# A change to a kernel

A Trainium2 kernel in raw Bass. Each change is traced through the code before it is run; then its result is given, and at the end why.

## The inputs

From the reference program:

~~~python
D_MODEL = 1024
BATCH = 1
SEQ = 256
DEPTH = 2
N_META = 16
N_A_LAYERS = DEPTH // 2
N_B_LAYERS = DEPTH - N_A_LAYERS
POOL_WINDOWS = (2, 4, 8, 16)
POOL_GROUP = D_MODEL // len(POOL_WINDOWS)
SB_HEADS = 16
SB_HEAD_DIM = D_MODEL // SB_HEADS
Q_BLOCK = 128
PEER_HEADS = 8
PEER_N_KEYS = 128
PEER_N_EXPERTS = PEER_N_KEYS * PEER_N_KEYS
PEER_TOPK = 16
PEER_QUERY_DIM = 256
PEER_HALF = PEER_QUERY_DIM // 2
PEER_CHUNK = 16
EPS = 1e-6
DEPTH_2 = 1
MEM_LEN = 256
MOBA_HEADS = 8
MOBA_HEAD_DIM = 64
MOBA_BLOCK = 256
MOBA_TOPK = 3
MOBA_Q_CHUNK = 32
RET_HEADS = 4
RET_QK_DIM = 128
RET_V_DIM = 128
RET_CHUNK = 128
ROPE_BASE = 10000.0
MEM_HEADS = 4
MEM_HEAD_DIM = 128
REL_BUCKETS = 32
REL_MAX_DIST = 2048
D_FF = 2816
CONV_WIDTH = 3
NEG_INF = -1e30
MOBA_W = MOBA_HEADS * MOBA_HEAD_DIM
RET_QK_W = RET_HEADS * RET_QK_DIM
RET_V_W = RET_HEADS * RET_V_DIM
MEM_W = MEM_HEADS * MEM_HEAD_DIM
IN_SPLIT_AT = tuple(int(s) for s in np.cumsum(IN_SIZES)[:-1])
D_IN = int(sum(IN_SIZES))
def setup_inputs(seed=0):
    out = dict(first_inputs(seed))
    for name, value in second_inputs(seed + 1).items():
        if name != "x":
            out[name + "_2"] = value
    return out
def setup_inputs(seed=0):
    import zlib
    import numpy as np
    out = dict(_drawn_inputs(seed))
    spreads = {}
    factors = {'kv_norm': 2.816,
     'k_norm': 5.648,
     'q_norm': 5.212,
     'g_mix_2': 4.879,
     'ret_gn_gain_2': 8.0,
     'g_mem_2': 8.0,
     'g_ffn_2': 14.77,
     'conv_b_2': 15.024,
     'g_final_2': 8.096,
     'rel_bias_2': 3.389}
    for name, (base, spread) in spreads.items():
        noise = np.random.default_rng([zlib.crc32(name.encode()), seed]).standard_normal(out[name].shape)
        drawn = base * np.exp(spread * noise) if base else spread * noise
        out[name] = jnp.asarray(drawn.astype(out[name].dtype))
    for name, factor in factors.items():
        out[name] = (out[name] * factor).astype(out[name].dtype)
    return out
~~~

## The kernel

This version passes the check below. Parts that the changes do not touch are left out, as marked.

~~~python
from contextlib import ExitStack
import numpy as np
import concourse.bass as bass
from concourse import mybir
D = 1024
SEQ = 256
META = 16
LTOK = SEQ + META
DC = D // 128
EPS = 1e-6
NEG = -1e30
EXPERTS = 128 * 128
PEER_H = 8
TOPK = 16
DFF = 2816
FFC = DFF // 128
RET_DK = 128
R = 6
# ... lines 19 to 24 stand in the diff
UNITS = [("pool", 2), ("wq", 16), ("keys", 2),
         ("kA", 8), ("vA", 8), ("qA", 8), ("oA", 8), ("wqA", 16), ("keysA", 2),
         ("kB", 8), ("vB", 8), ("qB", 8), ("oB", 8), ("wqB", 16), ("keysB", 2),
         ("in_T", 20), ("in_v", 12), ("mem_k", 4), ("mem_v", 4), ("in_z", 24),
         ("br", 12), ("out", 8), ("up", 44), ("down", 22)]
N_UNITS = sum(n for _, n in UNITS)
N_RING = N_UNITS - 6
FRONT = ["vA", "kA", "qA", "oA", "wqA", "vB", "kB", "qB", "oB", "wqB"]
PARTS = {"qa": ("in_T", 0, 4), "ka": ("in_T", 4, 4), "qr": ("in_T", 8, 4), "kr": ("in_T", 12, 4), "qm": ("in_T", 16, 4),
         "va": ("in_v", 0, 4), "vr": ("in_v", 4, 4), "gr": ("in_v", 8, 4)}
ORDER = ["pool", "wq"] + FRONT + ["mem_k", "mem_v", "vr", "gr", "va", "qr", "kr", "qa", "ka", "qm",
                                          "in_z", "br", "out", "up", "down"]
SIDE = dict(mem=3, memT=6, mem_k=9, mem_v=22, trev=36, n2=42, n2T=46, x=49, flip=56)
AHEAD = 6
AHEAD_AT = (62, 70, 78, 86, 94, 102)
PLAN_PE = [dict(kv=5, v=7, k=19, q=31, qe=36, kt=38, qt=41, stick=43, o=68, oe=72, f1=76, wq=77, wqe=82, qr=83, sc=85,
                wq2=85, wqe2=90, qr2=91, sc2=93),
           dict(kv=5, v=7, k=12, q=17, qe=22, kt=24, qt=27, stick=29, o=67, oe=71, f1=75, wq=76, wqe=81, qr=82, sc=84,
                wq2=84, wqe2=89, qr2=90, sc2=92)]
PLAN_DVE = [dict(kv=4, xT=6, kd=33, kn=35, qd=38, qn=40, stick=44, o=69, f1=74, topk=87, topk2=107, end=126),
            dict(kv=4, xT=6, kd=18, kn=20, qd=24, qn=26, stick=30, o=68, f1=73, topk=86, topk2=106, end=126)]
PLAN_ACT = [dict(kv=4, v=20, k=32, ks=34, kt=40, q=38, qs=39, qt=42, stick=44, o=69, f1=74, wq=80, wqe=83, sc=86, wq2=88,
                 wqe2=91, sc2=94, topk=87, topk2=107, end=126),
            dict(kv=4, v=13, k=18, ks=19, kt=26, q=24, qs=25, qt=28, stick=30, o=68, f1=73, wq=79, wqe=82, sc=85, wq2=87,
                 wqe2=90, sc2=93, topk=86, topk2=106, end=126)]
ACT_FROM = 86
PICKS = [(0, 0, 0, 1), (0, 0, 1, 1), (0, 0, 2, 2), (0, 0, 4, 2), (0, 0, 6, 2), (0, 2, 0, 1), (0, 1, 0, 4), (0, 1, 4, 4),
         (1, 0, 0, 4), (1, 0, 4, 4), (1, 1, 0, 4), (1, 1, 4, 4)]
PICK_AT = {(0, 1): (4, 12), (0, 2): (17, 27), (0, 4): (33, 45), (0, 6): (49, 59), (2, 0): (58, 66), (1, 0): (66, 92), (1, 4): (92, 118)}
HEAD_AT = {2: 0, 3: 7, 4: 15, 5: 23, 6: 31, 7: 39}
WARM = 34
def pick_steps(H):
# ... lines 57 to 84 left out
def program(nc, xin, metain, units, cols, cst, cs2, poolm, bc_rows, peer_u, peer_v, mem, rel, out):
# ... lines 86 to 94 left out
    with ctx:
# ... lines 96 to 98 left out
        def S(name):
            if name not in sems:
                sems[name] = ctx.enter_context(nc.semaphore(name))
            return sems[name]
# ... lines 103 to 131 left out
        a2 = sb("a2", [128, A2W])
        late = sb("late", [128, 4096])
        free2 = [0]
        def take2(n, at=None):
            if at is None:
                at = free2[0]
                free2[0] += n
            assert at + n <= A2W, (at, n)
            return a2[:, at:at + n]
        tv = take2(256)
        tif = take2(256)
        bv = take2(128)
        sel_a = take2(128)
        sel_b = take2(128)
        ia = take2(128)
        ib = take2(128)
        gates = [take2(128) for _ in range(3)]
        gm = take2(8)
        gs = take2(8)
        SMALL = free2[0]
        s_m = take2(256)
        hnm = take2(1024)
        qT0 = take2(4 * LTOK).rearrange("p (j t) -> p j t", t=LTOK)
        s_meta = take2(2048)
        s_sb0 = [take2(2048), take2(2048)]
        oh0 = take2(2048)
        ti = sb("ti", [128, 256], u32)
        bp = sb("bp", [128, 128], u32)
        pab = sb("pab", [128, 2, 128], u32)
        eidx = sb("eidx", [128, 3, 128], u32)
        dots = sb("dots", [128, 8])
        gel = sb("gel", [128, 8])
        diag = sb("diag", [128, ND, 128])
        cgt = sb("cgt", [128, 8])
        acc = sb("acc", [128, D])
        firsts = sb("firsts", [128, 16])
        pos_b = sb("pos_b", [128, 128])
        cga = sb("cga", [128, 8])
        eps = sb("eps", [128, 1])
        poolP = a1[:, 0:4 * 3 * LTOK].rearrange("p (g s t) -> p g s t", g=4, s=3)
        bcP = a1[:, 4096:5120]
        free2[0] = SMALL
        kT = take2(DC * 384).rearrange("p (c t) -> p c t", t=384)
        vk = take2(3 * D).rearrange("p (s d) -> p s d", d=D)
        LATE = free2[0]
        qT1 = take2(16 * 128).rearrange("p (j t) -> p j t", t=128)
        s_sb1 = take2(2048)
        oh1 = take2(2048)
# ... lines 180 to 190 stand in the diff
        tsb = sb("tsb", [128, 32])
        bcG = late[:, 2688:3200]
        oh2 = late[:, 3200:3712]
        def cs2_(name, a=0, n=128):
            at = CS2[name] + a
            if name in ("flip", "bucket", "future"):
                at -= CS2["flip"] if name == "flip" else CS2["bucket"] - 128
                return early[:, at:at + n]
            at -= 0 if name == "swap" else 128
            return late[:, at:at + n]
        qkT = a1[:, 0:5120].rearrange("p (j t) -> p j t", t=SEQ)
        yL = r1[:, 0:5120].rearrange("p (j t) -> p j t", t=SEQ)
        vtok = a1[:, 5120:8192].rearrange("p (k t d) -> p k t d", k=3, t=2)
        yH = r1[:, 8192:11264].rearrange("p (k c t) -> p k c t", k=3, c=4)
        aH, aL = [r1[:, o:o + FFC * SEQ].rearrange("p (j t) -> p j t", t=SEQ) for o in (0, FFC * SEQ)]
        WH = 3
        free2[0] = SMALL
        xH, xL = [r2[:, o:o + 2048].rearrange("p (c t) -> p c t", t=SEQ) for o in (SMALL, SMALL + 2048)]
        take2(4096)
        w_hi = [r2[:, SMALL + 4096 + i * 1024:SMALL + 5120 + i * 1024] for i in range(WH)]
        take2(WH * 1024)
        biasT = take2(8 * 256).rearrange("p (h y) -> p h y", y=256)
        pw_at = free2[0]
        pw = take2(2048).rearrange("p (b n) -> p b n", b=2)
        spare = take2(1024)
        mrg = [a2[:, 0:1024], spare]
        memx = pw
        up_cv = a2[:, pw_at:pw_at + 1024].rearrange("p (b k t) -> p b k t", b=2, k=2)
        aT = a2[:, pw_at + 1024:pw_at + 1536].rearrange("p (b t) -> p b t", b=2)
        kmT = h[:, 2, :].rearrange("p (j t) -> p j t", t=SEQ)
        vmem = hn[:, 2, :].rearrange("p (t d) -> p t d", t=2)
        keys1 = [h[:, 2, :], hn[:, 2, :]]
# ... lines 223 to 226 left out
        ps = ctx.enter_context(nc.psum_tensor("ps", [128, 8, 512], fp32))
        trev_d = nc.dram_tensor("trev_scratch", [8, 384], fp32, kind="Internal").ap()
# ... lines 229 to 241 left out
        assert sorted(in_dram + apart) == list(range(N_UNITS))
        assert len(in_dram) == N_RING
# ... lines 244 to 246 left out
        for m, place in enumerate([late[:, 2048:3072], late[:, 3072:4096], acc[:, :], a2[:, A2W - 1024:A2W]]):
# ... lines 248 to 250 left out
        assert ring_no[U0["wqA"]] % 2 == ring_no[U0["wqB"]] % 2 == R % 2 == 0
        def weights(n, m=1):
            if n in KEPT:
                return kept[:, KEPT[n]:KEPT[n] + m, :]
            if n in early_at:
                return early_at[n].unsqueeze(1)
            return wring[:, ring_no[n] % R:ring_no[n] % R + m, :]
        def loaded(n):
            if n in KEPT:
                return S("kept"), 16 * len(set(KEPT.values()))
# ... lines 261 to 279 left out
        def in_stick(n):
            plan = PLAN_DVE[(n - 16) // SLOTS - 1]
            return n >= 16 + SLOTS and plan["stick"] <= (n - 16) % SLOTS < plan["o"]
# ... lines 283 to 299 left out
        def _(sp):
# ... lines 301 to 306 left out
            for n in range(N_RING):
# ... lines 308 to 333 left out
                if n in KEPT:
                    if n < U0["wqB"]:
                        sp.wait_ge(S("sc0_pe"), PEER_H + 1)
                        sp.dma_start(weights(n)[:, 0, :], units[in_dram[n], :, :]).then_inc(S("kept"), 16)
# ... lines 338 to 350 left out
            def to(self, n):
                for k in range(self.n, min(int(n) - self.lag, SLOTS)):
                    self.slot(k)
                    self.n = k + 1
# ... lines 355 to 392 left out
        def _(pe):
            owed = {}
            def claim(*banks):
                for b in banks:
                    if b in owed:
                        pe.wait_ge(*owed.pop(b))
            def owe(sem, val, *banks):
                for b in banks:
                    owed[b] = (S(sem), val)
            unit_n = [0]
            def unit():
# ... lines 404 to 406 left out
                return weights(n)[:, 0, :]
            def used(ins):
                ins.then_inc(S("w_used"), 1)
            def transposes(tag, src, tiles, chunks=DC, tb=6):
                for n, t in enumerate(tiles):
                    P = TILES[t][1]
                    pe.wait_ge(S("x_ready"), AT[tag][2] + n + 1)
                    claim(tb, tb + 1)
# ... lines 415 to 419 left out
            def tokens_out(lhs, tiles, chunks, reader, b0=0, first=0, between=None):
                for n, t in enumerate(tiles):
                    claim(b0 + 2 * n, b0 + 2 * n + 1)
# ... lines 423 to 434 left out
            def cols_out(J, N, reader, banks, first=0, between=None, c0=0, x=xT):
                for j in range(J):
                    w = unit()
                    b = banks[j % len(banks)]
                    claim(b)
# ... lines 440 to 467 left out
            def mix(t, halves=(0, 1)):
                c0, P = TILES[t]
                for u in halves:
                    claim(2 * t + u)
# ... lines 472 to 483 left out
            def sums_begin(P, b=6):
                claim(b, b + 1)
                for j in range(2):
                    nc.tensor.matmul(ps[0:P, b + j, :], zb[:, 0:P], zb[:, :], start=True, stop=False)
            def keep_warm(n, b):
                claim(b)
                for _ in range(n):
                    nc.tensor.matmul(ps[:, b, :], zb[:, 0:128], zb[:, :], start=True, stop=True)
            def turn_half(tag, t, tb, a, ready, done):
                claim(tb + a)
# ... lines 494 to 529 left out
            def head_scores(hd, tiles):
                for t in tiles:
                    c0, P = TILES[t]
                    b, o = ((2, 0), (2, 256), (3, 0))[t]
                    if t != 1:
                        claim(b)
# ... lines 536 to 543 left out
            def head_unit(j):
                w = unit()
                claim(j % 2)
# ... lines 547 to 558 left out
            claim(0, 1)
# ... lines 560 to 595 left out
            def front(i, bg):
# ... lines 597 to 599 left out
                plan = PLAN_PE[i]
                def at(stage, j=0, J=1, end=None):
                    a = plan[stage]
                    bg.to(a + ((plan[end] if end else a) - a) * j / J)
                def pair():
# ... lines 605 to 607 left out
                    return weights(n, 2)
                def tok_turned(src, P, sem, val, done, reader, first, b=2):
                    pe.wait_ge(S(sem), val)
                    claim(b, b + 1)
# ... lines 612 to 616 left out
                def query_turned(b):
                    claim(b)
# ... lines 619 to 623 left out
                def query_half(hf, stage, end, turn_at, score_at):
                    for m in range(4):
                        b = 2 * hf + m // 2
                        w = pair()
                        if m % 2 == 0:
                            claim(b)
# ... lines 630 to 634 left out
                            owe("q1_raw", 4 * i + b + 1, b)
                        if m == 2:
                            query_turned(2 * hf)
                        at(stage, m + 1, 4, end)
                    at(turn_at)
                    query_turned(2 * hf + 1)
                    at(score_at)
                    pe.wait_ge(S("q1_ev"), 4 * i + 2 * hf + 2)
                    pe.wait_ge(S("ld_k"), 64)
                    claim(2 * hf, 2 * hf + 1)
                    for j in range(8 * hf, 8 * hf + 8):
                        last = nc.tensor.matmul(ps[:, j // 4, (j % 4) * 128:(j % 4 + 1) * 128], qT1[:, j, :],
                                                keys1[j // 8][:, (j % 8) * 128:(j % 8 + 1) * 128], start=True, stop=True)
                    last.then_inc(S("sc1_pe"), 1)
                    owe("sc1_ev", 2 * i + hf + 1, 2 * hf, 2 * hf + 1)
                hT = lambda t: hn[0:TILES[t][1], t, :]
                at("kv")
                transposes("kv" + X, hT, kvt, tb=2)
                at("v")
                pe.wait_ge(S("turned_out"), AT["kv" + X][3] + len(kvt))
                x_kv = lambda c, c0, P: xT[:, c, (128 if P == META else c0):(128 if P == META else c0) + P]
                tokens_out(x_kv, kvt, DC, "v_ev", first=2 * i, between=lambda c: at("v", c, DC, "k"))
                tokens_out(x_kv, kvt, DC, "k_raw", b0=2 * i, first=2 * i, between=lambda c: at("k", c, DC, "q"))
                tokens_out(lambda c, c0, P: xTq[:, c, :], [i], DC, "q_raw", first=i,
                           between=lambda c: at("q", c, DC, "qe"))
                at("kt")
                for n, t in enumerate(kvt):
                    tok_turned(kq_tok[n], TILES[t][1], "k_tok", 2 * i + n + 1, "kt_pe", "k_norm", 2 * i + n + 1,
                               (2, 0)[n])
                at("qt")
                tok_turned(kq_tok[2], 128, "q_tok", i + 1, "qt_pe", "q_norm", i + 1)
                at("stick")
# ... lines 667 to 675 stand in the diff
                transposes("f1" + X, hT, [i], tb=2)
                at("wq")
                pe.wait_ge(S("turned_out"), AT["f1" + X][3] + 1)
                query_half(0, "wq", "wqe", "qr", "sc")
                at("wq2")
                query_half(1, "wq2", "wqe2", "qr2", "sc2")
                bg.to(SLOTS + LAG)
            def stick(i, tick):
                kt = [0, 2] if i == 0 else [0, 1, 2]
                nk = len(kt)
                ones, tri = cc("ones", 128), cc("tri", 128)
                def z(p):
                    n = 8 * i + p
                    claim(0, 1)
                    for r in range(2):
                        rows = slice(64 * r, 64 * r + 64)
                        for a, k in enumerate(kt):
                            last = nc.tensor.matmul(ps[:, r, a * 128:(a + 1) * 128], kT[rows, p, k * 128:(k + 1) * 128],
                                                    qhT[rows, p, :], start=True, stop=True)
                    last.then_inc(S("z_pe"), 1)
# ... lines 696 to 704 stand in the diff
                        last = nc.tensor.matmul(out_, tri, sp_[:, :, a, :], start=True, stop=not later)
                        for b in later:
                            last = nc.tensor.matmul(out_, ones, sp_[:, :, b, :], start=False, stop=b == later[-1])
                    last.then_inc(S("c_pe"), 1)
# ... lines 709 to 735 stand in the diff
            (_, a_base), (_, b_base) = gathers(1)
            sums_begin(128)
            front(1, beside(a_base))
            sums_end(0, 4)
            def split_unit():
                n = unit_n[0]
                unit()
                pe.wait_ge(S("w_low"), n - SPLIT0 + 1)
                return high(n), low(n)
            def by_parts(dst, x, w, start, stop):
                for m, (a, b) in enumerate([(x[0], w[0]), (x[0], w[1]), (x[1], w[0])]):
                    last = nc.tensor.matmul(dst, a, b, start=start and m == 0, stop=stop and m == 2)
                return last
            def split_cols_unit(b, xs, second=None):
                wh, wl = split_unit()
                claim(b)
                for c in range(DC):
                    if c == 4 and second:
                        pe.wait_ge(S("x_low"), second)
                    e = slice(c * 128, (c + 1) * 128)
                    last = by_parts(ps[:, b, 0:SEQ], (wh[:, e], wl[:, e]), [x[:, c, :] for x in xs],
                                    c == 0, c == DC - 1)
                used(last)
            def split_halves_unit(u, b0):
                if u == 0:
                    claim(b0, b0 + 1)
                wh, wl = split_unit()
                for c in range(2):
                    e = slice(c * 512, (c + 1) * 512)
                    for t in range(2):
                        last = by_parts(ps[:, b0 + t, :], [x[:, 2 * u + c, t * 128:t * 128 + 128] for x in (xH, xL)],
                                        (wh[:, e], wl[:, e]), u + c == 0, u + c == 4)
                used(last)
            def split_tokens_unit(lhs, c, chunks, b0):
                if c == 0:
                    claim(b0, b0 + 1, b0 + 2, b0 + 3)
# ... lines 772 to 780 left out
            def turn(src, t, b0, chunks, sem):
                claim(*range(b0, b0 + chunks // 4))
# ... lines 783 to 786 left out
            claim(6, 7)
# ... lines 788 to 796 left out
            claim(2, 3)
# ... lines 798 to 808 left out
            claim(0)
# ... lines 810 to 816 left out
            claim(0, 1, 2, 3)
# ... lines 818 to 827 left out
            def ahead(i, t):
# ... lines 829 to 834 left out
                if u == 0:
                    claim(b0 + t)
# ... lines 837 to 859 left out
            def swap(j):
# ... lines 861 to 863 left out
                claim(b)
# ... lines 865 to 867 left out
            def ret_scores(hd):
                b = 4 + hd % 2
                pe.wait_ge(S("rot"), 4 + hd + 1)
                claim(b)
# ... lines 872 to 875 left out
            def ret_values():
                pe.wait_ge(S("vr_ev"), 2)
                pe.wait_ge(S("rs_sb"), 4)
                claim(6, 7)
# ... lines 880 to 887 left out
            def soft_s(n):
                b = n % 2
                claim(b)
# ... lines 891 to 902 left out
            def soft_t(n):
# ... lines 904 to 906 left out
                claim(b)
# ... lines 908 to 915 left out
            def soft_o(n):
# ... lines 917 to 919 left out
                claim(b)
# ... lines 921 to 962 left out
            for k, after in enumerate([("y_low", 8), ("yr_low", 2), ("y_low", 12)]):
                pe.wait_ge(S(after[0]), after[1])
# ... lines 965 to 988 left out
        def _(act):
# ... lines 990 to 1001 left out
            def t_out(tag, tiles, dst, scale=1.0, tb=6):
                for n, t in enumerate(tiles):
                    c0, P = TILES[t]
                    act.wait_ge(S("turned"), AT[tag][3] + n + 1)
                    nc.scalar.activation(dst(c0, P), ps2(tb).rearrange("p (c n) -> p c n", n=128)[:, :, 0:P],
                                         ACT.Copy, scale=scale).then_inc(S("turned_out"), 1)
            def tokens_ev(units_done, tiles, dst, sem, func=ACT.Copy, b0=0):
# ... lines 1009 to 1018 left out
            for c in range(DC):
                act.wait_ge(S("pool_pe"), c + 1)
                nc.scalar.activation(xT[:, c, :], ps[:, c, 0:LTOK], ACT.Copy, scale=gcol("mix0", c))\
# ... lines 1022 to 1026 left out
            def coef(t, k, n):
                c, p = slice(k % 8, k % 8 + 1), pe_slots[n]
                act.wait_ge(S("gelu"), n + 1)
                nc.scalar.activation(cga[:, c], gel[:, c], ACT.Copy, scale=gates[t][:, k:k + 1]).then_inc(S("cga"), 1)
                act.wait_ge(S("cga"), act_slots[n + 1])
                unit_mat, W = (cc("sel", 16), 16) if t == 2 else (ident, 128)
                if p >= ND:
                    act.wait_ge(S("vsum"), p + 1 - ND)
                nc.scalar.activation(diag[:, p % ND, 0:W], unit_mat, ACT.Copy, scale=cga[:, c]).then_inc(S("diag_a"), 1)
# ... lines 1036 to 1044 left out
            def x_row(t):
                nc.scalar.activation(ps2(4), hT(t), ACT.Copy).then_inc(S("x_row"), 1)
            def y_out(t, m):
                act.wait_ge(S("y_pe"), m)
                nc.scalar.activation(hh(t), ps2(META_BANK if t == 2 else 6, TILES[t][1]), ACT.Copy).then_inc(S("y"), 1)
# ... lines 1050 to 1060 left out
            def q_out(a, b, hd):
                nc.scalar.activation(qT0[:, 2 * hd % 4:2 * hd % 4 + 2, a:b], ps[:, 0:2, a:b], ACT.Copy)\
                    .then_inc(S("q0_ev"), 1)
            def scores_out(hd, tiles):
                e = slice(256 * hd, 256 * hd + 256)
                for t in tiles:
                    if t == 2:
                        nc.scalar.activation(s_meta[0:META, e], ps[0:META, 3, 0:256], ACT.Copy).then_inc(S("scM"), 1)
                        act.wait_ge(S("scM"), hd + 1)
                        act.dma_start(s_m[hd * META:(hd + 1) * META, :], s_meta[0:META, e]).then_inc(S("md"), 16)
                    else:
                        nc.scalar.activation(s_sb0[t][:, e], ps[:, 2, 256 * t:256 * t + 256], ACT.Copy)\
# ... lines 1073 to 1075 left out
            nc.scalar.activation(xT[:, 0:4, 0:128], ps[:, 6, :].rearrange("p (c n) -> p c n", n=128), ACT.Copy)\
# ... lines 1077 to 1119 left out
            def front(i, bg):
                X = "AB"[i]
                kvt = [0, 2] if i == 0 else [1]
                plan = PLAN_ACT[i]
                def at(stage, j=0, J=1, end=None):
                    a = plan[stage]
                    bg.to(a + ((plan[end] if end else a) - a) * j / J)
# ... lines 1127 to 1132 left out
                y_out(*((2, 2), (1, 3))[i])
                at("kv")
                act.wait_ge(S("y"), 2 + i)
                squares("kv" + X, hh, hT, kvt, (6, 8)[i])
                root("kv" + X, rs[:, (6, 8)[i]:(6, 8)[i] + len(kvt)])
                at("v")
                act.wait_ge(S("kv_zero"), 1)
                tokens_ev(U0["v" + X] + 8, kvt, lambda t: vk[0:TILES[t][1], t, :], "v_ev")
                at("k")
                act.wait_ge(S("w_used"), U0["k" + X] + 8)
                for n, t in enumerate(kvt):
                    P, raw = TILES[t][1], ps2(2 * i + 2 * n, TILES[t][1])
                    nc.scalar.activation(kq_tok[n][0:P, :], raw, ACT.Copy)
                    nc.scalar.activation(kq_sq[n][0:P, :], raw, ACT.Square).then_inc(S("k_raw"), 1)
                at("ks")
                act.wait_ge(S("k_sum"), i + 1)
                rstd_64(hsum[:, 0:16 * len(kvt)], "k_ln", i + 1, "k_rstd")
                at("q")
                act.wait_ge(S("w_used"), U0["q" + X] + 8)
                nc.scalar.activation(kq_tok[2], ps2(0), ACT.Copy)
                nc.scalar.activation(kq_sq[2], ps2(0), ACT.Square).then_inc(S("q_raw"), 1)
                at("qs")
                act.wait_ge(S("q_sum"), i + 1)
                rstd_64(hsum[:, 32:48], "q_ln", i + 1, "q_rstd")
                at("kt")
                for n, t in enumerate(kvt):
                    P, k0 = TILES[t][1], (256 if t == 2 else 128 * t)
                    act.wait_ge(S("kt_pe"), 2 * i + n + 1)
                    nc.scalar.activation(kT[:, :, k0:k0 + P], ps2((2, 0)[n]).rearrange("p (c n) -> p c n", n=128)[:, :, 0:P],
                                         ACT.Copy, scale=gcol("knorm")).then_inc(S("k_norm"), 1)
                at("qt")
                act.wait_ge(S("qt_pe"), i + 1)
# ... lines 1165 to 1171 stand in the diff
                root("f1" + X, rs[:, 11 + i:12 + i])
                t_out("f1" + X, [i], lambda c0, P: xT[:, :, c0:c0 + P], tb=2)
                def query_raw(b):
                    act.wait_ge(S("w_used"), U0["wq" + X] + 4 * b + 4)
                    nc.scalar.activation(s_sb1[:, 512 * b:512 * b + 512], ps[:, b, :], ACT.Copy).then_inc(S("q1_raw"), 1)
                def query_out(b):
                    act.wait_ge(S("q1_pe"), 4 * i + b + 1)
                    nc.scalar.activation(qT1[:, 4 * b:4 * b + 4, :].rearrange("p j t -> p (j t)"), ps[:, b, :], ACT.Copy)\
                        .then_inc(S("q1_ev"), 1)
                def half_out(hf, stage, end, score_at):
                    at(stage)
                    query_raw(2 * hf)
                    at(end)
                    query_out(2 * hf)
                    query_raw(2 * hf + 1)
                    query_out(2 * hf + 1)
                    at(score_at)
                    act.wait_ge(S("sc1_pe"), 2 * i + hf + 1)
                    nc.scalar.activation(s_sb1[:, 1024 * hf:1024 * hf + 1024], ps2(2 * hf), ACT.Copy)\
                        .then_inc(S("sc1_ev"), 1)
                half_out(0, "wq", "wqe", "sc")
                half_out(1, "wq2", "wqe2", "sc2")
                at("topk", gate_share(4), 1, "topk2")
                gate_exps(1, i, 0)
                at("topk2", gate_share(4), 1, "end")
                gate_exps(1, i, 4)
                bg.to(SLOTS)
            def stick(i, tick):
# ... lines 1200 to 1229 stand in the diff
            x_row(0)
            (_, a_base), (_, b_base) = gathers(1)
            front(1, beside(a_base, 1, 0))
            x_row(1)
            def w_high(n):
                if SPLIT0 <= n < N_RING:
                    act.wait_ge(*loaded(n))
                    if n >= SPLIT0 + AHEAD:
                        act.wait_ge(S("w_used"), n + 1 - (WH if n >= SPLIT0 + AHEAD + WH else AHEAD))
                    nc.scalar.activation(high(n), weights(n)[:, 0, :], ACT.Copy).then_inc(S("w_high"), 1)
            def x_high(tag, t, c0=0, c1=DC, done=1):
                act.wait_ge(S("turned_out"), AT[tag][3] + done)
                nc.scalar.activation(xH[:, c0:c1, t * 128:(t + 1) * 128],
                                     xT[:, c0:c1, t * 128:(t + 1) * 128], ACT.Copy).then_inc(S("x_high"), 1)
            def square_half(src, t, a, col):
                nc.scalar.activation(hn[:, t, half(a)], src, ACT.Square, scale=1.0 / 32,
                                     accum_out=ss[:, (COL2[col] if a else col):(COL2[col] if a else col) + 1])\
                    .then_inc(S("squared"), 1)
            def root_sum(tag, col):
                act.wait_ge(S("var_ready"), AT[tag][1] + 1)
                nc.scalar.activation(rs[:, col:col + 1], rs[:, col:col + 1], ACT.Sqrt, bias=eps[:, :])\
                    .then_inc(S("std_ready"), 1)
            bg = beside(b_base, 1, 1)
            bg.to(SIDE["mem"])
            y_out(0, 4)
            act.wait_ge(S("ld_mem"), 16)
            squares("nm", lambda t: memx[:, t, :], lambda t: (spare, hn[:, 0, :])[t], [0, 1], 15)
            root("nm", rs[:, 15:17])
            for j in range(4):
                bg.to(SIDE["mem_k"] + 3 * (j + 1))
                act.wait_ge(S("w_used"), U0["mem_k"] + j + 1)
                nc.scalar.activation(kmT[:, j, :], ps[:, j % 2, 0:256], ACT.Copy).then_inc(S("km_ev"), 1)
            bg.to(SIDE["trev"])
            act.wait_ge(S("w_used"), U0["mem_v"] + 4)
            for t in range(2):
                nc.scalar.activation(vmem[:, t, :], ps[:, 2 + t, :], ACT.Copy).then_inc(S("vm_ev"), 1)
# ... lines 1266 to 1272 left out
            rows = bass.AP(trev_d.tensor, 0, [[1, 128], [384, 8], [1, 256]])
            act.dma_start(pw.rearrange("p b n -> p (b n)").rearrange("p (h y) -> p h y", y=256), rows)\
# ... lines 1275 to 1278 left out
            nc.scalar.activation(biasT.rearrange("p h y -> p (h y)"), ps[:, 0:4, :].rearrange("p b n -> p (b n)"),
                                 ACT.Copy).then_inc(S("bias"), 1)
# ... lines 1281 to 1292 left out
            def in_v(k, name, b0, sem, func=ACT.Copy):
# ... lines 1294 to 1305 left out
            for j in range(20):
                w_high(n0 + j + 2)
                act.wait_ge(S("w_used"), n0 + j + 1)
                nc.scalar.activation(qkT[:, IN_T[j], :], ps[:, j % 4, 0:256], ACT.Copy).then_inc(S("iT_ev"), 1)
# ... lines 1310 to 1323 left out
            def soft_tev(n):
                b = 2 + n % 2
                w_ = 384 if n < 8 else 512
# ... lines 1327 to 1329 left out
                nc.scalar.activation(pw[:, n % 2, 512:512 + w_], ps[:, b, 0:w_], ACT.Copy).then_inc(S("pt_ev"), 1)
            def soft_oev(n):
# ... lines 1332 to 1338 left out
                nc.scalar.activation(dst, ps[r, 4 + n % 2, 0:256], ACT.Copy).then_inc(S("y_high"), 1)
            n0 = U0["in_z"]
            soft_e(0)
            for n in range(12):
# ... lines 1343 to 1354 left out
                if n in YR_AT:
                    t = YR_AT.index(n)
                    act.wait_ge(S("yr_pe"), t + 1)
                    nc.scalar.activation(yH[:, 1, :, t * 128:(t + 1) * 128],
                                         ps[:, 2 + (n + 1) % 2, :].rearrange("p (c n) -> p c n", n=128), ACT.Copy)\
                        .then_inc(S("yr_high"), 1)
                if n % 2:
                    m = n // 2
                    act.wait_ge(S("w_used"), n0 + 4 * m + 4)
                    for t in range(2):
                        nc.scalar.activation(zs[m // 2][t][:, (m % 2) * 512:(m % 2 + 1) * 512], ps[:, 6 + t, :], ACT.Copy)\
# ... lines 1366 to 1374 left out
            for t in range(2):
                act.wait_ge(S("mg_pe"), t + 1)
                nc.scalar.activation(xH[:, :, t * 128:(t + 1) * 128],
                                     ps2(4 + 2 * t).rearrange("p (c n) -> p c n", n=128), ACT.Copy)\
# ... lines 1379 to 1390 left out
            def a_high(j):
                act.wait_ge(S("a_T"), j + 1)
                nc.scalar.activation(aH[:, j, :], aT[:, j % 2, :], ACT.Copy).then_inc(S("a_high"), 1)
# ... lines 1394 to 1417 left out
        def _(dve):
# ... lines 1419 to 1466 left out
            for u in range(2):
                dve.wait_ge(*loaded(u))
                w4 = weights(u)[:, 0, :].rearrange("p (g c d) -> p g c d", g=2, c=2)
# ... lines 1470 to 1483 left out
            def topk(l, t, h0=0, tick=lambda share: None):
# ... lines 1485 to 1492 left out
                def step(n=1):
                    steps[0] += n
                    tick(steps[0] / pick_steps(H))
# ... lines 1496 to 1589 left out
            def coef(t, k, n, gate):
                if on_act(n):
                    return
                unit_mat, W = (cc("sel", 16), 16) if t == 2 else (ident, 128)
# ... lines 1594 to 1612 left out
                v.tensor_scalar(diag[:, p % ND, 0:W], unit_mat, gel[:, k % 8:k % 8 + 1], gate,
# ... lines 1614 to 1639 left out
            def front(i, bg):
                X = "AB"[i]
                kvt = [0, 2] if i == 0 else [1]
                plan = PLAN_DVE[i]
                def at(stage, j=0, J=1, end=None):
                    a = plan[stage]
                    bg.to(a + ((plan[end] if end else a) - a) * j / J)
# ... lines 1647 to 1651 left out
                    tok3 = tok.rearrange("p (g e) -> p g e", e=64)
                    v.tensor_tensor(tok3, tok3, hsum[0:P, cols].unsqueeze(2).to_broadcast([P, 16, 64]), ALU.mult)\
                        .then_inc(S(sem), 1)
                if i == 0:
                    dve.wait_ge(S("dot"), 16 + SLOTS)
                    v.memset(kT[:, :, LTOK:384], 0.0)
                    v.memset(vk[:, 2, :], 0.0).then_inc(S("kv_zero"), 1)
                at("kv")
                norm("kv" + X, kvt, (6, 8)[i])
                at("xT")
                dve.wait_ge(S("w_used"), U0["wq"] + 16 if i == 0 else U0["wqA"] + 16)
                for n, t in enumerate(kvt):
                    P = TILES[t][1]
                    c0 = 128 if t == 2 else TILES[t][0]
                    dve.wait_ge(S("turned"), AT["kv" + X][3] + n + 1)
                    src = ps2(2).rearrange("p (c n) -> p c n", n=128)[:, :, 0:P]
                    last = v.tensor_tensor(xT[:, :, c0:c0 + P], src, gains("kvn", P), ALU.mult)
                    if t == i:
                        last = v.tensor_tensor(xTq, src, gains("mix1", P), ALU.mult)
                    last.then_inc(S("turned_out"), 1)
                k_rows = [TILES[t][1] for t in kvt]
                at("kd")
                for n, P in enumerate(k_rows):
                    last = head_sums(kq_sq[n][0:P, :], "k_raw", 2 * i + n + 1, slice(16 * n, 16 * n + 16))
                last.then_inc(S("k_sum"), 1)
                at("kn")
                dve.wait_ge(S("k_rstd"), i + 1)
                for n, P in enumerate(k_rows):
                    heads_scaled(kq_tok[n][0:P, :], slice(16 * n, 16 * n + 16), "k_tok")
                at("qd")
                head_sums(kq_sq[2], "q_raw", i + 1, slice(32, 48)).then_inc(S("q_sum"), 1)
                at("qn")
# ... lines 1684 to 1690 stand in the diff
                dve.wait_ge(S("ld_f"), 32)
                norm("f1" + X, [i], 11 + i, gain=bcF[:, :])
                for hf, (a, b) in enumerate([("topk", "topk2"), ("topk2", "end")]):
                    at(a)
                    dve.wait_ge(S("sc1_ev"), 2 * i + hf + 1)
                    topk(1, i, 4 * hf, lambda share: at(a, share, 1, b))
                bg.to(SLOTS)
            def stick(i, tick):
                nk = 2 + i
                W = nk * 128
# ... lines 1701 to 1728 stand in the diff
            (_, a_base), (_, b_base) = gathers(1)
            front(1, Beside(straight(0, a_base)))
            flush(0, a_base, SLOTS)
            def w_low(n):
                if SPLIT0 <= n < N_RING:
                    dve.wait_ge(S("w_high"), n - SPLIT0 + 1)
                    v.tensor_tensor(low(n), weights(n)[:, 0, :], high(n), ALU.subtract).then_inc(S("w_low"), 1)
            def x_low(t):
                e = slice(t * 128, (t + 1) * 128)
                dve.wait_ge(S("x_high"), 1)
                v.tensor_tensor(xL[:, :, e], xT[:, :, e], xH[:, :, e], ALU.subtract).then_inc(S("x_low"), 1)
            bg = Beside(straight(1, b_base))
            bg.to(SIDE["mem"])
            norm("nm", [0, 1], 15, src=lambda t: memx[:, t, :], dst=lambda t: memx[:, t, :])
            bg.to(SIDE["memT"] + 1)
            t_out("nm", [0, 1], "gmem", free=U0["wqB"] + 16, tb=2)
            bg.to(SIDE["trev"] + 2)
            dve.wait_ge(S("trev_pe"), 1)
            dve.wait_ge(S("turned"), AT["nm"][3] + 2)
            v.tensor_tensor(pw[0:8, 0, 0:384], ps[0:8, 0, 0:384], cs2_("future", 0, 384)[0:8, :],
                            ALU.add).then_inc(S("trev_sb"), 1)
            bg.to(SIDE["n2"])
            norm("n2A", [0], 13)
            bg.to(SIDE["n2T"] + 1)
            t_out("n2A", [0], "gmix", free=U0["mem_v"] + 4, tb=2)
            bg.to(SIDE["x"] + 1)
            x_low(0)
            for i, k in enumerate(AHEAD_AT):
                bg.to(k + 1)
                w_low(SPLIT0 + i)
            bg.to(SLOTS)
# ... lines 1760 to 2096 left out
~~~

## The check

Each version is built for the chip and then run in the instruction-level simulator with its race detector on. The run must end, and the outputs must be finite and agree with the reference within bounds. A version can fail by a data race, a semaphore race, a deadlock, NaN or inf, wrong values, a read of memory that it has not written, or a refusal by the build. The simulator fills memory that was never written with NaN and refuses most reads of bytes that still belong to an earlier tile.

## Change 1, to the kernel above

~~~diff
--- before.py
+++ after.py
@@ -19,6 +19,8 @@
 NU = 6
 NV = 8
 ND = 6
+TURNS = 9
+PE_TURN = 0.4
 GB = 32
 SLOTS = PEER_H * TOPK
 TILES = [(0, 128), (128, 128), (256, META)]
@@ -180,11 +182,18 @@
         free2[0] = LATE
         qhT = take2(DC * 128).rearrange("p (c t) -> p c t", t=128)
         oT = take2(DC * 128).rearrange("p (c t) -> p c t", t=128)
-        st_ = take2(2 * 2 * 768)
-        st = st_.rearrange("p (b k n) -> p b k n", b=2, k=2)
+        st_at = free2[0]
+        st_ = take2(3072)
         kq_tok = [st_[:, 0:1024], st_[:, 1024:2048], oT.rearrange("p c t -> p (c t)")]
         kq_sq = [st_[:, 2048:3072], oT.rearrange("p c t -> p (c t)"), st_[:, 2048:3072]]
+        xTq_at = free2[0]
         xTq = take2(DC * 128).rearrange("p (c t) -> p c t", t=128)
+        assert xTq_at == st_at + 3072
+        loop = a2[:, st_at:st_at + 3840].rearrange("p (b n) -> p b n", n=768)
+        def z_of(p, n):
+            return loop[:, p % 3, 0:n]
+        def t_of(p, n):
+            return loop[:, 3 + p % 2, 0:n]
         keys0 = late[:, 0:2048]
         kept = late[:, :].rearrange("p (n d) -> p n d", d=1024)
         early = sb("early", [128, 896])
@@ -667,9 +676,9 @@
                 pe.wait_ge(S("k_norm"), 2 + i)
                 pe.wait_ge(S("q_norm"), i + 1)
                 pe.wait_ge(S("v_ev"), 2 + i)
-                stick(i, lambda p: at("stick", p, 8, "o"))
+                stick(i, lambda p: at("stick", p, TURNS, "o"))
                 pe.wait_ge(S("o_ev"), 8 * (i + 1))
-                claim(8, 9)
+                claim(8)
                 tokens_out(lambda c, c0, P: oT[:, c, 0:P], [i], DC, "wo_h", first=i,
                            between=lambda c: at("o", c, DC, "oe"))
                 at("f1")
@@ -696,9 +705,9 @@
                     owe("z_sb", n + 1, 0, 1)
                 def after(p):
                     n = 8 * i + p
-                    sp_ = st[:, p % 2, 1, 0:nk * 256].rearrange("p (r k n) -> p r k n", r=2, k=nk)
+                    sp_ = t_of(p, nk * 256).rearrange("p (r k n) -> p r k n", r=2, k=nk)
                     pe.wait_ge(S("sp"), n + 1)
-                    claim(*(2, 3)[0:nk - 1])
+                    claim(*(2, 3, 8)[0:2 * nk - 3])
                     for a in range(nk):
                         later = list(range(a + 1, nk - 1)) if a < nk - 1 else list(range(nk - 1))
                         out_ = ps2(2)[:, a * 256:(a + 1) * 256]
@@ -709,27 +718,28 @@
                     owe("dd", n + 1, *(2, 3)[0:nk - 1])
                 def values(p):
                     n = 8 * i + p
-                    w_ = st[:, p % 2, 0, 0:nk * 256].rearrange("p (r k n) -> p r k n", r=2, k=nk)
+                    w_ = z_of(p, nk * 256).rearrange("p (r k n) -> p r k n", r=2, k=nk)
                     pe.wait_ge(S("w"), n + 1)
-                    claim(8 + p % 2)
+                    claim(8)
                     for r in range(2):
                         rows = slice(64 * r, 64 * r + 64)
                         v = slice(p * 128 + 64 * r, p * 128 + 64 * r + 64)
                         for a, k in enumerate(kt):
-                            last = nc.tensor.matmul(ps[rows, p % 2, 384:512], vk[:, k, v], w_[:, r, a, :],
+                            last = nc.tensor.matmul(ps[rows, 3, 384:512], vk[:, k, v], w_[:, r, a, :],
                                                     start=a == 0, stop=a == nk - 1)
                     last.then_inc(S("o_pe"), 1)
-                    owe("o_ev", n + 1, 8 + p % 2)
+                    owe("o_ev", n + 1, 8)
                 z(0)
-                for p in range(8):
+                z(1)
+                for p in range(9):
+                    tick(p + PE_TURN)
+                    if p < 8:
+                        after(p)
                     if p:
                         values(p - 1)
-                    if p < 7:
-                        z(p + 1)
-                    tick(p)
-                    after(p)
-                tick(8)
-                values(7)
+                    if p < 6:
+                        z(p + 2)
+                tick(9)
             sums_begin(128)
             front(0, beside(b_base))
             sums_end(1, 3)
@@ -1165,7 +1175,7 @@
                 nc.scalar.activation(qhT.rearrange("p c t -> p (c t)"), ps2(2), ACT.Copy, scale=gcol("qnorm"))\
                     .then_inc(S("q_norm"), 1)
                 at("stick")
-                stick(i, lambda p: at("stick", p, 8, "o"))
+                stick(i, lambda p: at("stick", p, TURNS, "o"))
                 at("f1")
                 act.wait_ge(S("wo_h"), i + 1)
                 squares("f1" + X, hh, hT, [i], 11 + i)
@@ -1200,30 +1210,31 @@
                 nk = 2 + i
                 def front_(p):
                     n = 8 * i + p
-                    t_ = st[:, p % 2, 1, 0:nk * 256]
+                    t_ = t_of(p, nk * 256)
                     act.wait_ge(S("tmin"), n + 1)
                     nc.scalar.activation(t_, t_, ACT.Exp).then_inc(S("ex"), 1)
                     act.wait_ge(S("ex"), n + 1)
                     nc.scalar.activation(t_, t_, ACT.Ln, bias=1.0).then_inc(S("ln"), 1)
                 def weights(p):
                     n = 8 * i + p
-                    w_ = st[:, p % 2, 0, 0:nk * 256]
+                    w_ = z_of(p, nk * 256)
                     act.wait_ge(S("dd"), n + 1)
                     nc.scalar.activation(w_, w_, ACT.Exp).then_inc(S("w"), 1)
                 def out_(p):
                     n = 8 * i + p
                     act.wait_ge(S("o_pe"), n + 1)
-                    nc.scalar.activation(oT[:, p, :], ps[:, p % 2, 384:512], ACT.Copy).then_inc(S("o_ev"), 1)
+                    nc.scalar.activation(oT[:, p, :], ps[:, 3, 384:512], ACT.Copy).then_inc(S("o_ev"), 1)
                 act.preload_act_table_set("natural_log_exp_and_others")
                 front_(0)
-                for p in range(8):
+                for p in range(9):
+                    if p:
+                        weights(p - 1)
                     if p < 7:
                         front_(p + 1)
-                    if p:
-                        out_(p - 1)
-                    weights(p)
+                    if p > 1:
+                        out_(p - 2)
                     tick(p + 1)
-                    if p < 7:
+                    if p < 8:
                         act.preload_act_table_set("natural_log_exp_and_others")
                 out_(7)
             front(0, beside(b_base, 0, 1))
@@ -1684,7 +1695,7 @@
                 dve.wait_ge(S("q_rstd"), i + 1)
                 heads_scaled(kq_tok[2], slice(32, 48), "q_tok")
                 at("stick")
-                stick(i, lambda p, more=0: bg.to(min(plan["o"], int(plan["stick"] + (plan["o"] - plan["stick"]) * p / 8) + more)))
+                stick(i, lambda p: at("stick", p, TURNS, "o"))
                 at("f1")
                 dve.wait_ge(S("w_used"), U0["o" + X] + 8)
                 v.tensor_tensor(hh(i), hh(i), ps2(0), ALU.add).then_inc(S("wo_h"), 1)
@@ -1701,28 +1712,37 @@
                 valid = cc("valid", 384)[:, 384 - W:384].unsqueeze(1).to_broadcast([128, 2, W])
                 def logits(p):
                     n = 8 * i + p
-                    z_, t_ = st[:, p % 2, 0, 0:2 * W], st[:, p % 2, 1, 0:2 * W]
+                    z_, t_ = z_of(p, 2 * W), t_of(p, 2 * W)
                     dve.wait_ge(S("z_pe"), n + 1)
-                    if p >= 2:
-                        dve.wait_ge(S("o_pe"), n - 1)
+                    if p >= 3:
+                        dve.wait_ge(S("o_pe"), n - 2)
                     v.scalar_tensor_tensor(z_.rearrange("p (r w) -> p r w", r=2), ps[:, 0:2, 0:W], 0.125, valid,
                                            ALU.mult, ALU.add).then_inc(S("z_sb"), 1)
                     dve.wait_ge(S("z_sb"), n + 1)
                     v.scalar_tensor_tensor(t_, z_, -1.0, z_, ALU.mult, ALU.min).then_inc(S("tmin"), 1)
-                logits(0)
-                for p in range(8):
+                def softplus(p):
                     n = 8 * i + p
-                    z_, t_ = st[:, p % 2, 0, 0:2 * W], st[:, p % 2, 1, 0:2 * W]
+                    z_, t_ = z_of(p, 2 * W), t_of(p, 2 * W)
                     dve.wait_ge(S("ln"), n + 1)
                     v.scalar_tensor_tensor(t_, z_, 0.0, t_, ALU.max, ALU.add).then_inc(S("sp"), 1)
-                    if p < 7:
-                        logits(p + 1)
-                    tick(p, 1)
+                def lessened(p):
+                    n = 8 * i + p
+                    z_ = z_of(p, 2 * W)
                     dve.wait_ge(S("c_pe"), n + 1)
+                    if p and nk == 3:
+                        dve.wait_ge(S("o_pe"), n)
                     v.tensor_tensor(z_.rearrange("p (r k n) -> p r k n", r=2, k=nk),
                                     z_.rearrange("p (r k n) -> p r k n", r=2, k=nk),
                                     ps2(2)[:, 0:2 * W].rearrange("p (k r n) -> p r k n", r=2, k=nk), ALU.subtract)\
                         .then_inc(S("dd"), 1)
+                logits(0)
+                for p in range(9):
+                    if p < 8:
+                        softplus(p)
+                    if p:
+                        lessened(p - 1)
+                    if p < 7:
+                        logits(p + 1)
                     tick(p + 1)
             front(0, Beside(straight(1, b_base)))
             flush(1, b_base, SLOTS)
~~~

### Trace

1. The hunks in order.
 - Constants TURNS = 9 and PE_TURN = 0.4.
 - SBUF: `st` is replaced by `loop`, five 768-column slots from `st_at`. z takes slots p%3, t takes 3+p%2.
 - PE front: tick spacing 9; `claim(8)` replaces `claim(8, 9)`.
 - PE `after`: t from `t_of`, claims `(2, 3, 8)[0:2*nk-3]`.
 - PE `values`: the output moves to bank 3, columns 384:512, under key 8. The loop becomes nine trips with z two ahead.
 - ACT: slots renamed, `weights` one trip later, `out_` two behind, bank 3 read.
 - DVE: tick lambda changed; the loop is split into `softplus`, `lessened`, `logits`, with new `o_pe` waits.

2. Space. `st_` stays 2*2*768 = 3072 columns and xTq 1024, so the total is unchanged. `loop` spans 3840, inside 4096, so t slot 4 (columns 3072:3840) lies on xTq's first 768. The assert `xTq_at == st_at + 3072` holds because the takes are adjacent.

3. Does t slot 4 destroy xTq before use? xTq is read by the q matmuls on PE, ahead of `stick`. The first write to slot 4 is `logits(1)`, after `dve.wait_ge(S("z_pe"), n + 1)`, an increment of a later PE matmul. The Trainium skill's tensor-engine page has MATMULs complete in program order, so xTq is finished with. In the other direction, front(1)'s DVE write of xTq follows `lessened(7)`, which waited c_pe 8, past PE's last read of slot 4.

4. The other aliases. kq_tok[0:2] (0:2048) are read by the PE transposes before z. kq_sq[2] (2048:3072) is read by DVE itself before `q_sum`, and z slot 2 (1536:2304) and t slot 3 (2304:3072) are written by DVE later, behind semaphore waits. After the loop, ACT's `query_raw` writes s_sb1 over z slots 0 to 2; ACT has passed `out_(7)`, which waits o_pe 8, so all values reads are done. oT is still written only after o_pe.

5. z slot reuse. `logits(3)`, i=0, writes slot 0 and waits `o_pe` n-2 = 1, which is values(0). `logits(7)` writes slot 1 and waits 5, values(4). With i=1, p=3, n=11, the wait is 9 = values(0) of that front. The count is exact.

6. t slot reuse. `logits(p+1)` on DVE trip p follows `lessened(p-1)`, which waited c_pe for p-1. That is the last PE read of slot (p+1)%2. For p=1, logits(2) follows c_pe(0). ACT's in-place Exp and Ln precede sp, hence c_pe.

7. z in-place writes. `softplus` reads z, then increments sp; PE `after` waits sp; `lessened` waits c_pe, so it writes later. ACT's Exp waits dd; PE `values` waits w.

8. PSUM, front 0 (nk=2). The claim slice is [0:1], bank 2 only, and c covers 512 columns, bank 2 only. Does values(0) write bank 3 while its earlier reader is active? Key 3 is not claimed there, but PE waited `q_norm` i+1 before `stick`, and that increment is on ACT's read of `ps2(2)`. Later values claim key 8, i.e. o_ev of the previous pair. DVE reads only 2*W = 512 columns, bank 2.

9. PSUM, front 1 (nk=3). The slice [0:3] claims 2, 3, 8; c covers bank 2 and columns 0:256 of bank 3. PE trip p: after(p) waits dd(p-1) and o_ev of values(p-2), so neither reader is on bank 3. values(p-1) then writes bank 3. `lessened(p)` waits c_pe and, for p>0, o_pe n = 8+p, exactly values(p-1), so no DVE read meets that write. values(p) waits w(p), later than dd(p).

10. Do ACT `out_(p-1)` and DVE `lessened(p)` read bank 3 together? Both become eligible at the same o_pe value, and the Trainium skill's PSUM page counts read against read as a collision. The ACT order decides it: out_(p-1) comes in ACT trip p+1, after `weights(p)`, which waits dd(p), incremented by `lessened(p)`. The next DVE read, lessened(p+1), waits c_pe(p+1), and after(p+1) claimed o_ev of out_(p-1). Last: out_(6) follows weights(7), hence dd(7), and out_(7) follows it. The pair is separated on both sides.

11. Accumulation bits. values' start=True clears bank 3's bits on quadrants where c's bank 3 group is already complete; after(p)'s groups run whole before values(p-1). The two r halves sit on rows 0:64 and 64:128, separate quadrants. No open group is cut.

12. Banks 0 and 1. z(0), z(1) at the start: z(1) waits z_sb 8i+1, given by DVE's leading logits(0). z(p+2) waits z_sb(p+1), from DVE trip p. z runs to z(7) at p=5; DVE's logits run to 7 at p=6. After the loop `tokens_out` claims 0,1, and f1's transposes claim 2,3; bank 3's out read is covered by `o_ev` 8(i+1).

13. Deadlock by trips. Trip 0: logits(0), ACT front_(0), softplus(0), logits(1) (z_pe 2 is available), front_(1), after(0), z(2). Trip p on DVE: ln(p) came from ACT trip p-1; lessened(p-1) needs c_pe(p-1) and values(p-2), both in PE trip p-1; logits(p+1) needs z(p+1), also PE trip p-1. ACT trip p needs dd(p-1) and tmin(p+1), DVE trip p, then o_pe(p-2). PE trip p needs sp(p), dd(p-1), out_(p-2), w(p-1), all from those. Trip 8: lessened(7) needs values(6) from PE trip 7; values(7) closes it. No cycle.

14. Background ticks. DVE in tick(p+1), front 0, stands at slot 44+25(p+1)/9. PE can pass its own trip p and reach tick(p+1.4), 43+25(p+1.4)/9 less its lag, without another stick step from DVE, slightly further than the replaced spacing gave. With diag depth 6, DVE asks for a vsum six slots back, which leaves about six slots less the lag. If PE's tick needs a DVE slot beyond tick(p), DVE trip p has no unmet need from PE trip p. The lag value and slot bodies are left out, so the margin is not exact.

15. ACT tables: a preload follows each tick up to p=7, so front_ and weights(7) at p=8 have the set, with Exp and Ln both in it. Operands: no DVE instruction has two PSUM inputs, and nothing new touches PSUM from GpSimd. Key 9 vanishes everywhere shown. Shapes 512 or 768 split by r=2, k, n=128.

16. Weighing. The riskiest access is ACT's read of bank 3 beside DVE's in front 1; `act.wait_ge(S("dd"), n + 1)` in weights(p) ahead of out_(p-1), with the key-8 claim in `after`, closes it. No fault was met; the forecast is a pass, with residual doubt in the unseen background slots.

Verdict before the run: it passes the check (chance of passing: 87 in 100).

### Result

The version passed the check. It also gave the right result on a Trainium2 chip.

## Why change 1 passed

A near version failed with a data race:

~~~text
PsumBankConflict: PSUM bank conflict (core 0): PE WRITE(ps) and the earlier DVE READ(ps) both use PSUM bank 0, partitions 0-31, and nothing orders them: the earlier instruction is DVE instruction #768 and engine PE is only synchronized with DVE instructions through #767.
[cut]
~~~

From that version to this one:

~~~diff
--- before.py
+++ after.py
@@ -679,5 +679,5 @@
                 stick(i, lambda p: at("stick", p, TURNS, "o"))
                 pe.wait_ge(S("o_ev"), 8 * (i + 1))
-                claim(8, 9)
+                claim(8)
                 tokens_out(lambda c, c0, P: oT[:, c, 0:P], [i], DC, "wo_h", first=i,
                            between=lambda c: at("o", c, DC, "oe"))
@@ -708,5 +708,5 @@
                     sp_ = t_of(p, nk * 256).rearrange("p (r k n) -> p r k n", r=2, k=nk)
                     pe.wait_ge(S("sp"), n + 1)
-                    claim(*(2, 3)[0:nk - 1])
+                    claim(*(2, 3, 8)[0:2 * nk - 3])
                     for a in range(nk):
                         later = list(range(a + 1, nk - 1)) if a < nk - 1 else list(range(nk - 1))
@@ -721,13 +721,13 @@
                     w_ = z_of(p, nk * 256).rearrange("p (r k n) -> p r k n", r=2, k=nk)
                     pe.wait_ge(S("w"), n + 1)
-                    claim(8 + p % 2)
+                    claim(8)
                     for r in range(2):
                         rows = slice(64 * r, 64 * r + 64)
                         v = slice(p * 128 + 64 * r, p * 128 + 64 * r + 64)
                         for a, k in enumerate(kt):
-                            last = nc.tensor.matmul(ps[rows, p % 2, 384:512], vk[:, k, v], w_[:, r, a, :],
+                            last = nc.tensor.matmul(ps[rows, 3, 384:512], vk[:, k, v], w_[:, r, a, :],
                                                     start=a == 0, stop=a == nk - 1)
                     last.then_inc(S("o_pe"), 1)
-                    owe("o_ev", n + 1, 8 + p % 2)
+                    owe("o_ev", n + 1, 8)
                 z(0)
                 z(1)
@@ -1224,5 +1224,5 @@
                     n = 8 * i + p
                     act.wait_ge(S("o_pe"), n + 1)
-                    nc.scalar.activation(oT[:, p, :], ps[:, p % 2, 384:512], ACT.Copy).then_inc(S("o_ev"), 1)
+                    nc.scalar.activation(oT[:, p, :], ps[:, 3, 384:512], ACT.Copy).then_inc(S("o_ev"), 1)
                 act.preload_act_table_set("natural_log_exp_and_others")
                 front_(0)
@@ -1730,4 +1730,6 @@
                     z_ = z_of(p, 2 * W)
                     dve.wait_ge(S("c_pe"), n + 1)
+                    if p and nk == 3:
+                        dve.wait_ge(S("o_pe"), n)
                     v.tensor_tensor(z_.rearrange("p (r k n) -> p r k n", r=2, k=nk),
                                     z_.rearrange("p (r k n) -> p r k n", r=2, k=nk),
~~~

The easiest break is the values output sharing a PSUM bank with a reader. In the near version `values(p - 1)` wrote columns 384:512 of bank `(p - 1) % 2` while DVE's `logits(p + 1)` read `ps[:, 0:2, 0:W]`. That matmul waits for `w`, hence `dd(p - 1)`, and through its claim for the `o_ev` of an older pair, and neither covers `logits(p + 1)`; the new DVE loop runs `lessened(p - 1)` just before `logits(p + 1)`. The message fits: PE synchronized through #767 (likely the subtract), and #768 (likely the logits read) unordered, in bank 0.

The kernel before the change used the same banks safely: DVE ran `logits(p + 1)` before the subtract giving `dd(p)`, and PE issued `z(p + 1)` after `values(p - 1)`.

This version writes `ps[rows, 3, 384:512]`, away from banks 0 and 1. In front 0 the c sums use only bank 2. In front 1 they reach bank 3, so two lines guard it: `claim(*(2, 3, 8)[0:2 * nk - 3])` holds `after(p)` behind earlier readers, and `dve.wait_ge(S("o_pe"), n)` holds `lessened(p)` behind `values(p - 1)`. ACT's `out_(p - 1)` follows `weights(p)`, hence `dd(p)`.

The rule is the PSUM page's: two engines must not access one bank and quadrant at once, even at different columns. The message shows the checker applying it.

The trace in hindsight. Steps 9 and 10 decided it: the waits on bank 3 recount correctly, 8 + p for both `out_(p-1)` and `lessened(p)` in front 1. Step 12 handled banks 0 and 1 through z alone; it did not name the earlier collision of values with the logits read, though step 1 had noted the move to bank 3.

Step 14 rested on left-out lines: "DVE asks for a vsum six slots back" is printed only for ACT, as `act.wait_ge(S("vsum"), p + 1 - ND)`. The run settles its open doubt for this version: the background ticks do not deadlock. The chip result was also right.

To carry over. When a pipelined loop is reordered so that scores are issued further ahead, recheck each PSUM bank where one engine's output shares space with another engine's later read: find the semaphore the writer waits on and see whether that read comes before or after its increment.
